# PSUM bank allocation of the attention phase: one shared eight-buffer pool replaced by a round-robin set of eight single-buffer pools, with small tidying in the attention loop

A Trainium2 kernel in Tile, reviewed for correctness before it was run.

## The reference

~~~python
import math
import jax, jax.numpy as jnp
from jax import lax
import numpy as np
D_MODEL = 2048
BATCH = 1
SEQ = 256
DEPTH = 2
N_MIXERS = 2
N_MLA_LAYERS = (DEPTH + 1) // 2
N_SSM_LAYERS = DEPTH // 2
D_FF = 4 * D_MODEL
RMS_EPS = 1e-6
MLA_HEADS = 16
QK_NOPE_DIM = 128
QK_ROPE_DIM = 64
QK_HEAD_DIM = QK_NOPE_DIM + QK_ROPE_DIM
V_HEAD_DIM = 128
Q_LORA_RANK = 512
KV_LORA_RANK = 512
MLA_IN_DIM = Q_LORA_RANK + KV_LORA_RANK + QK_ROPE_DIM
ROPE_THETA = 10000.0
Q_BLOCK = 128
SSM_EXPAND = 2
SSM_D_INNER = SSM_EXPAND * D_MODEL
SSM_HEAD_DIM = 64
SSM_HEADS = SSM_D_INNER // SSM_HEAD_DIM
SSM_GROUPS = 8
SSM_HEADS_PER_GROUP = SSM_HEADS // SSM_GROUPS
SSM_STATE = 128
SSM_CONV_WIDTH = 4
SSM_CHUNK = 256
SSM_CONV_DIM = SSM_D_INNER + 2 * SSM_GROUPS * SSM_STATE
SSM_IN_DIM = SSM_D_INNER + SSM_CONV_DIM + SSM_HEADS
kernel_name = "hybrid_mla_mamba2_sqrelu_trunk"
def rms_norm(x, g):
    xf = x.astype(jnp.float32)
    y = xf * lax.rsqrt(jnp.mean(xf * xf, axis=-1, keepdims=True) + RMS_EPS)
    return (y * g.astype(jnp.float32)).astype(x.dtype)
def rope_tables(positions):
    inv_freq = ROPE_THETA ** (-jnp.arange(0, QK_ROPE_DIM, 2, dtype=jnp.float32) / QK_ROPE_DIM)
    ang = positions.astype(jnp.float32)[..., None] * inv_freq
    return jnp.cos(ang), jnp.sin(ang)
def apply_rope(x, cos, sin):
    x1, x2 = jnp.split(x, 2, axis=-1)
    c = cos[:, :, None, :].astype(x.dtype)
    s = sin[:, :, None, :].astype(x.dtype)
    return jnp.concatenate([x1 * c - x2 * s, x2 * c + x1 * s], axis=-1)
def causal_block_attention(q, k, v):
    B, S, H, Dq = q.shape
    n_blk = S // Q_BLOCK
    scale = Dq ** -0.5
    q_blocks = q.reshape(B, n_blk, Q_BLOCK, H, Dq).transpose(1, 0, 2, 3, 4)
    k_pos = jnp.arange(S)
    def one_block(args):
        blk_idx, q_blk = args
        s = jnp.einsum('bqhd,bkhd->bhqk', q_blk, k, preferred_element_type=jnp.float32) * scale
        q_pos = blk_idx * Q_BLOCK + jnp.arange(Q_BLOCK)
        mask = k_pos[None, :] <= q_pos[:, None]
        p = jax.nn.softmax(jnp.where(mask, s, -jnp.inf), axis=-1).astype(v.dtype)
        return jnp.einsum('bhqk,bkhd->bqhd', p, v)
    o = lax.map(one_block, (jnp.arange(n_blk), q_blocks))
    return o.transpose(1, 0, 2, 3, 4).reshape(B, S, H, v.shape[-1])
def mla_mixer(h, cos, sin, w_in, q_norm_g, w_uq, kv_norm_g, w_ukv, qn_g, kn_g, w_o):
    B, S, _ = h.shape
    a = h @ w_in
    c_q, c_kv, k_rope = jnp.split(a, [Q_LORA_RANK, Q_LORA_RANK + KV_LORA_RANK], axis=-1)
    q = (rms_norm(c_q, q_norm_g) @ w_uq).reshape(B, S, MLA_HEADS, QK_HEAD_DIM)
    kv = (rms_norm(c_kv, kv_norm_g) @ w_ukv).reshape(B, S, MLA_HEADS, QK_NOPE_DIM + V_HEAD_DIM)
    k_nope, v = jnp.split(kv, [QK_NOPE_DIM], axis=-1)
    k_rope = jnp.broadcast_to(k_rope[:, :, None, :], (B, S, MLA_HEADS, QK_ROPE_DIM))
    k = jnp.concatenate([k_nope, k_rope], axis=-1)
    q = rms_norm(q, qn_g)
    k = rms_norm(k, kn_g)
    q = jnp.concatenate([q[..., :QK_NOPE_DIM], apply_rope(q[..., QK_NOPE_DIM:], cos, sin)], axis=-1)
    k = jnp.concatenate([k[..., :QK_NOPE_DIM], apply_rope(k[..., QK_NOPE_DIM:], cos, sin)], axis=-1)
    o = causal_block_attention(q, k, v)
    return o.reshape(B, S, MLA_HEADS * V_HEAD_DIM) @ w_o
def causal_depthwise_conv(x, w, b):
    C = x.shape[-1]
    out = lax.conv_general_dilated(
        x, w[:, None, :], window_strides=(1,), padding=[(SSM_CONV_WIDTH - 1, 0)],
        dimension_numbers=('NWC', 'WIO', 'NWC'), feature_group_count=C)
    return out + b
def ssd_chunked_scan(x, dt, a, b, c):
    B, S, G, HG, P = x.shape
    N = b.shape[-1]
    L = math.gcd(S, SSM_CHUNK)
    nc = S // L
    xdt = x.astype(jnp.float32) * dt[..., None]
    log_a = dt * a
    def to_chunks(t):
        return t.reshape((B, nc, L) + t.shape[2:]).swapaxes(0, 1)
    xs = (to_chunks(xdt), to_chunks(log_a),
          to_chunks(b.astype(jnp.float32)), to_chunks(c.astype(jnp.float32)))
    tril = jnp.tril(jnp.ones((L, L), dtype=bool))
    def chunk_step(state, inp):
        x_c, la_c, b_c, c_c = inp
        cum = jnp.cumsum(la_c, axis=1)
        diff = cum[:, :, None] - cum[:, None, :]
        decay = jnp.exp(jnp.where(tril[None, :, :, None, None], diff, -jnp.inf))
        cb = jnp.einsum('blgn,bsgn->blsg', c_c, b_c)
        y_diag = jnp.einsum('blsgh,bsghp->blghp', cb[..., None] * decay, x_c)
        y_off = jnp.einsum('blgn,bghpn->blghp', c_c, state) * jnp.exp(cum)[..., None]
        decay_to_end = jnp.exp(cum[:, -1:] - cum)
        new_state = state * jnp.exp(cum[:, -1])[..., None, None] + jnp.einsum(
            'blgn,blghp->bghpn', b_c, x_c * decay_to_end[..., None])
        return new_state, y_diag + y_off
    state0 = jnp.zeros((B, G, HG, P, N), jnp.float32)
    _, ys = lax.scan(chunk_step, state0, xs)
    return ys.swapaxes(0, 1).reshape(B, S, G, HG, P)
def ssm_mixer(h, w_in, conv_w, conv_b, dt_bias, a_log, d_skip, norm_g, w_out):
    B, S, _ = h.shape
    zxbcdt = h @ w_in
    z, xbc, dt = jnp.split(zxbcdt, [SSM_D_INNER, SSM_D_INNER + SSM_CONV_DIM], axis=-1)
    xbc = jax.nn.silu(causal_depthwise_conv(xbc, conv_w, conv_b))
    xs, b_in, c_in = jnp.split(xbc, [SSM_D_INNER, SSM_D_INNER + SSM_GROUPS * SSM_STATE], axis=-1)
    xs = xs.reshape(B, S, SSM_GROUPS, SSM_HEADS_PER_GROUP, SSM_HEAD_DIM)
    b_in = b_in.reshape(B, S, SSM_GROUPS, SSM_STATE)
    c_in = c_in.reshape(B, S, SSM_GROUPS, SSM_STATE)
    dt = jax.nn.softplus(dt.astype(jnp.float32) + dt_bias.astype(jnp.float32))
    dt = dt.reshape(B, S, SSM_GROUPS, SSM_HEADS_PER_GROUP)
    a = -jnp.exp(a_log.astype(jnp.float32)).reshape(SSM_GROUPS, SSM_HEADS_PER_GROUP)
    y = ssd_chunked_scan(xs, dt, a, b_in, c_in)
    y = y + d_skip.astype(jnp.float32).reshape(SSM_GROUPS, SSM_HEADS_PER_GROUP)[..., None] * xs.astype(jnp.float32)
    y = y.reshape(B, S, SSM_D_INNER) * jax.nn.silu(z.astype(jnp.float32))
    y = y.reshape(B, S, SSM_GROUPS, SSM_D_INNER // SSM_GROUPS)
    y = y * lax.rsqrt(jnp.mean(y * y, axis=-1, keepdims=True) + RMS_EPS)
    y = (y.reshape(B, S, SSM_D_INNER) * norm_g.astype(jnp.float32)).astype(h.dtype)
    return y @ w_out
def squared_relu_mlp(h, w_in, w_out):
    u = jax.nn.relu(h @ w_in)
    return (u * u) @ w_out
def setup_inputs(seed: int = 0) -> dict:
    key = jax.random.key(seed)
    ks = jax.random.split(key, 24)
    f32 = jnp.float32
    res_scale = (2 * DEPTH) ** -0.5
    def w(k, shape, fan_in, scale=1.0):
        return jax.random.normal(k, shape, f32) * (scale * fan_in ** -0.5)
    def gain(k, shape):
        return 1.0 + 0.02 * jax.random.normal(k, shape, f32)
    NA, NB = N_MLA_LAYERS, N_SSM_LAYERS
    x = jax.random.normal(ks[0], (BATCH, SEQ, D_MODEL), f32)
    offset = jax.random.randint(ks[1], (BATCH, 1), 0, 4096, dtype=jnp.int32)
    positions = offset + jnp.arange(SEQ, dtype=jnp.int32)[None, :]
    dt0 = jnp.exp(jax.random.uniform(ks[17], (NB, SSM_HEADS), f32,
                                     minval=math.log(1e-3), maxval=math.log(1e-1)))
    return {
        "x": x,
        "positions": positions,
        "mix_norm_g": gain(ks[2], (DEPTH, D_MODEL)),
        "mlp_norm_g": gain(ks[3], (DEPTH, D_MODEL)),
        "mlp_w_in": w(ks[4], (DEPTH, D_MODEL, D_FF), D_MODEL),
        "mlp_w_out": w(ks[5], (DEPTH, D_FF, D_MODEL), D_FF, res_scale),
        "mla_w_in": w(ks[6], (NA, D_MODEL, MLA_IN_DIM), D_MODEL),
        "mla_q_norm_g": gain(ks[7], (NA, Q_LORA_RANK)),
        "mla_w_uq": w(ks[8], (NA, Q_LORA_RANK, MLA_HEADS * QK_HEAD_DIM), Q_LORA_RANK),
        "mla_kv_norm_g": gain(ks[9], (NA, KV_LORA_RANK)),
        "mla_w_ukv": w(ks[10], (NA, KV_LORA_RANK, MLA_HEADS * (QK_NOPE_DIM + V_HEAD_DIM)), KV_LORA_RANK),
        "mla_qk_norm_q": gain(ks[11], (NA, QK_HEAD_DIM)),
        "mla_qk_norm_k": gain(ks[12], (NA, QK_HEAD_DIM)),
        "mla_w_o": w(ks[13], (NA, MLA_HEADS * V_HEAD_DIM, D_MODEL), MLA_HEADS * V_HEAD_DIM, res_scale),
        "ssm_w_in": w(ks[14], (NB, D_MODEL, SSM_IN_DIM), D_MODEL),
        "ssm_conv_w": w(ks[15], (NB, SSM_CONV_WIDTH, SSM_CONV_DIM), SSM_CONV_WIDTH),
        "ssm_conv_b": 0.02 * jax.random.normal(ks[16], (NB, SSM_CONV_DIM), f32),
        "ssm_dt_bias": dt0 + jnp.log(-jnp.expm1(-dt0)),
        "ssm_a_log": jnp.log(jax.random.uniform(ks[18], (NB, SSM_HEADS), f32, minval=1.0, maxval=16.0)),
        "ssm_d": gain(ks[19], (NB, SSM_HEADS)),
        "ssm_norm_g": gain(ks[20], (NB, SSM_D_INNER)),
        "ssm_w_out": w(ks[21], (NB, SSM_D_INNER, D_MODEL), SSM_D_INNER, res_scale),
    }
def reference(x, positions, mix_norm_g, mlp_norm_g, mlp_w_in, mlp_w_out,
              mla_w_in, mla_q_norm_g, mla_w_uq, mla_kv_norm_g, mla_w_ukv,
              mla_qk_norm_q, mla_qk_norm_k, mla_w_o,
              ssm_w_in, ssm_conv_w, ssm_conv_b, ssm_dt_bias, ssm_a_log, ssm_d,
              ssm_norm_g, ssm_w_out):
    cos, sin = rope_tables(positions)
    for i in range(DEPTH):
        h = rms_norm(x, mix_norm_g[i])
        j = i // N_MIXERS
        if i % N_MIXERS == 0:
            mix = mla_mixer(h, cos, sin, mla_w_in[j], mla_q_norm_g[j], mla_w_uq[j],
                            mla_kv_norm_g[j], mla_w_ukv[j], mla_qk_norm_q[j],
                            mla_qk_norm_k[j], mla_w_o[j])
        else:
            mix = ssm_mixer(h, ssm_w_in[j], ssm_conv_w[j], ssm_conv_b[j], ssm_dt_bias[j],
                            ssm_a_log[j], ssm_d[j], ssm_norm_g[j], ssm_w_out[j])
        x = x + mix
        h = rms_norm(x, mlp_norm_g[i])
        x = x + squared_relu_mlp(h, mlp_w_in[i], mlp_w_out[i])
    return x
_drawn_inputs = setup_inputs
def setup_inputs(seed=0):
    import zlib
    import numpy as np
    out = dict(_drawn_inputs(seed))
    spreads = {}
    factors = {'mix_norm_g': 4.522,
     'mlp_norm_g': 3.376,
     'mla_q_norm_g': 8.0,
     'mla_kv_norm_g': 8.0,
     'mla_qk_norm_q': 8.0,
     'mla_qk_norm_k': 8.0,
     'ssm_conv_b': 27.01,
     'ssm_d': 64.0,
     'ssm_norm_g': 47.015}
    for name, (base, spread) in spreads.items():
        noise = np.random.default_rng([zlib.crc32(name.encode()), seed]).standard_normal(out[name].shape)
        drawn = base * np.exp(spread * noise) if base else spread * noise
        out[name] = __import__('jax').numpy.asarray(drawn.astype(out[name].dtype))
    for name, factor in factors.items():
        out[name] = (out[name] * factor).astype(out[name].dtype)
    return out
~~~

## The kernel before

This version passed the check below.

Parts that the change does not touch are left out, as marked.

~~~python
import math
from contextlib import ExitStack
import numpy as np
import concourse.bacc as bacc
import concourse.bass as bass
import concourse.tile as tile
from concourse import bass_utils, mybir
F32 = mybir.dt.float32
F32R = mybir.dt.float32r
I32 = mybir.dt.int32
AF = mybir.ActivationFunctionType
ALU = mybir.AluOpType
AX = mybir.AxisListType
PSUM = bass.MemoryType.PSUM
P = 128
S = 256
D = 2048
FF = 8192
EPS = 1e-6
HEADS = 16
UNITS = 8
HD = 192
GROUPS = 8
SCALE = HD ** -0.5
NEG = -1.0e30
LEAST = -3.0e38
MAGIC = 12582912.0
C_ID, C_G0, C_GQ, C_GK, C_MQ, C_TRI, C_SEL = 0, 128, 144, 336, 528, 656, 784
C_INV, C_DTB, C_ALOG, C_CW, C_CB, C_DSK, C_END = 848, 880, 944, 1008, 1200, 1248, 1312
def inv_two_pi_parts():
# ... lines 31 to 39 left out
    return parts
class Unit:
    def __init__(self, key, nk, n, loads, make):
        self.key, self.nk, self.n, self.loads, self.make = key, nk, n, loads, make
class Load:
    def __init__(self, pool, src):
        self.pool, self.src, self.tile = pool, src, None
class Flow:
    def __init__(self, nc, pools, seq, ahead):
        self.nc, self.pools, self.ahead = nc, pools, ahead
        self.units = [u for entry in seq for u in entry(self)]
        self.loaded, self.done, self.at = 0, 0, 0
        self.split = {}
    def fetch(self, ld, cuts=None, beside=None):
        n = ld.src.shape[-1]
        ld.tile = self.pools[ld.pool].tile([P, 1024], F32, tag=ld.pool, name=f"w{ld.pool}{self.loaded}")
# ... lines 56 to 59 left out
    def load(self, upto, cuts=None, beside=None):
        while self.loaded < min(upto, len(self.units)):
            for ld in self.units[self.loaded].loads:
                self.fetch(ld, cuts, beside)
            self.loaded += 1
    def halves(self, raw, n, step=None):
        nc = self.nc
        h = self.pools["wh"].tile([P, 1024], F32R, tag="wh", name=f"wh{self.done}")
        lo = self.pools["wl"].tile([P, 1024], F32R, tag="wl", name=f"wl{self.done}")
# ... lines 69 to 73 left out
    def narrow_halves(self, raw):
        nc = self.nc
        out = []
        for q, p in enumerate(("wh", "wl")):
            t = self.pools[p].tile([P, 1024], F32R, tag=p, name=f"{p}{self.done}")
# ... lines 79 to 84 left out
    def convert(self, upto):
        while self.done < min(upto, len(self.units)):
            self.load(self.done + 1)
            self.split[self.done] = self.units[self.done].make()
# ... lines 89 to 96 left out
    def more(self, key):
        return self.at < len(self.units) and self.units[self.at].key == key
    def piece(self, key):
        while True:
# ... lines 101 to 117 left out
        return out
    return units
def part(key, src):
    def units(flow):
        ld = Load("raw", src)
        return [Unit(key, 2, 512, [ld], lambda: flow.halves(ld.tile, 1024))]
    return units
def seven(layer, p, src):
    state = {}
    def quarter(d, i, j):
        return src[2 * i + d // 2, 2 * p + j][:, (d % 2) * 1024:(d % 2) * 1024 + 1024]
    def unit(flow, name, d):
        nc = flow.nc
        st = state.setdefault(d, {})
        add = lambda out, a, b: nc.vector.tensor_tensor(st[out].tile, st[a].tile, st[b].tile, ALU.add)
        halves = lambda q: flow.halves(st[q].tile, 1024)
        def make():
            if name == "N7":
                add("b22", "b12", "b22")
                out = halves("b22")
                if d in LATE5:
                    nc.gpsimd.dma_start(st["b12"].tile, quarter(d, 0, 0), accum_op=ALU.add)
                return out
            if name == "N5" and d not in LATE5:
                add("b12", "b11", "b12")
                return halves("b12")
            if name == "N6":
                add("b11", "b11", "b22")
                out = halves("b11")
                nc.gpsimd.dma_start(st["b11"].tile, quarter(d, 1, 0), accum_op=ALU.add)
                return out
            return halves({"M1": "b11", "N4": "b11", "N5": "b12"}.get(name, name))
        def load(k, pool, q):
            st[k] = Load(pool, quarter(d, *q))
            return st[k]
        loads = {"M1": lambda: [load("b11", "rx", (0, 0))],
                 "N7": lambda: [load("b12", B12, (0, 1)), load("b22", "raw", (1, 1))],
                 "M2": lambda: [load("M2", "raw", (1, 0))], "N3": lambda: [load("N3", "raw", (1, 1))]}
        return Unit(("s", layer, p, name, d), 2, 512, loads.get(name, list)(), make)
    return unit
class Trunk:
    def __init__(self, tc, ctx, d, out):
        self.tc, self.nc, self.d, self.out = tc, tc.nc, d, out
        nc = self.nc
        pool = lambda name, bufs, **kw: ctx.enter_context(tc.tile_pool(name=name, bufs=bufs, **kw))
        self.c = pool("const", 1)
        self.st = pool("stat", 24)
        self.res = pool("res", 1)
        self.xtp = pool("xt", 8)
        self.k4 = pool("k4", 8)
        self.s2 = pool("s2", 8)
        self.gb = pool("gb", 2)
        self.wp = {"raw": pool("raw", 6), "wh": pool("wh", 4), "wl": pool("wl", 4)}
        self.queue, self.pump = [], None
        self.nsm = 0
        self.uid = 0
    def name(self, s):
        self.uid += 1
        return f"{s}_{self.uid}"
    def banks(self, ctx, *sizes):
        pools = [ctx.enter_context(self.tc.tile_pool(name=name, bufs=n, space=PSUM, reuse_waits="tile"))
                 for name, n in zip(("acc", "sm", "yp"), sizes)]
        self.acc, self.sm, self.yp = pools + pools[-1:] * (3 - len(pools))
    def ps(self, pool, name):
        return pool.tile([P, 512], F32, tag=pool.name, name=self.name(name))
    def later(self, n, fn):
        self.queue.append([n, fn])
    def tick(self):
        ready = []
        for e in self.queue:
            e[0] -= 1
        ready = [e for e in self.queue if e[0] < 0]
        self.queue = [e for e in self.queue if e[0] >= 0]
        for e in ready:
            e[1]()
        if self.pump:
            self.pump()
    def drain(self):
        while self.queue:
            self.tick()
    def stat(self, n):
        return self.st.tile([P, 16], F32, tag="st", name=self.name("st"))[:, :n]
    def scratch(self):
        return self.s2.tile([P, 512], F32, tag="s2", name=self.name("s2"))
    def acc_tile(self):
        return self.ps(self.acc, "acc")
    def bank(self, wide=True):
        if wide == "acc":
            return self.acc_tile()
        self.nsm += 1
        if wide and self.nsm % 2:
            return self.ps(self.yp, "yp")
        return self.ps(self.sm, "sm")
    def ktile(self, pool, dt=F32R):
        return pool.tile([P, 4, 256], dt, tag=pool.name, name=self.name(pool.name))
    def rsqrt(self, ssq, n, width, eps=EPS, scale=None):
# ... lines 214 to 219 left out
        return r
    def square_sum(self, src, acc, scale=1.0):
        n = src.shape[-1]
        junk = self.scratch()
        self.nc.scalar.activation(junk[:, :n], src, AF.Square, scale=scale, accum_out=acc)
    def split_out(self, h, lo, src):
        self.nc.scalar.activation(h, src, AF.Copy)
# ... lines 227 to 230 left out
    def transposed(self, src, h, lo, wide=True):
        b = self.bank(wide)
        for j in range(4):
            self.nc.tensor.transpose(b[:, j * P:(j + 1) * P], src[:, j * P:(j + 1) * P], self.ident)
        self.split_out(h, lo, b.rearrange("p (k n) -> p k n", k=4))
    def block(self, keys, lhs, n=512, accs=None, first=True, last=True, mid=()):
# ... lines 237 to 240 left out
        for ik, key in enumerate(keys):
            for nk, wh, wl, end in self.flow.piece(key):
                en = last and ik == len(keys) - 1 and end
                for q in range(nk):
                    for t in range(2):
# ... lines 246 to 268 left out
    def narrow_block(self, key, tiles, then, lag=1):
        nc = self.nc
        w = [t.rearrange("p (k n) -> p k n", n=P) for t in self.flow.next(key)[1]]
        acc = self.bank(False)
        for kt in range(16):
            for i in range(2):
                nc.tensor.matmul(acc[:, :256], w[kt // 8][:, kt % 8], tiles[kt // 4][i][:, kt % 4],
                                 start=kt == 0 and i == 0, stop=kt == 15 and i == 1)
        s = self.scratch()
        nc.vector.tensor_copy(s[:, :256], acc[:, :256])
        def fold():
            b = self.bank(False)
            for t in range(2):
                nc.tensor.matmul(b[:, t * 64:(t + 1) * 64], s[:, t * P:(t + 1) * P], self.cst[:, C_SEL:C_SEL + 64],
# ... lines 283 to 297 left out
    def gain_tile(self, src):
        t = self.gb.tile([P, 512], F32, tag="gb", name=self.name("gb"))
# ... lines 300 to 338 left out
    def start(self, seq):
        nc, d = self.nc, self.d
        self.flow = Flow(nc, self.wp, seq, (6, 3))
        cst = self.c.tile([P, C_END], F32, name="cst")
        self.cst = cst
        self.ident = cst[:, C_ID:C_ID + P]
        self.mhalf = self.c.tile([P, 16], F32, name="mhalf")
        warm = self.s2.tile([P, 512], F32R, tag="s2", name="warm")
        nc.vector.memset(warm.bitcast(F32), 1.0)
        bank = self.ps(self.sm, "warmed")
        for _ in range(WARM):
            nc.tensor.matmul(bank, warm[:, :P], warm, start=True, stop=True)
        nc.gpsimd.memset(self.mhalf, -0.5)
        nc.scalar.dma_start(cst[:, C_G0:C_GQ], d["cst"][:, C_G0:C_GQ])
# ... lines 353 to 362 left out
        self.pos = self.c.tile([P, 2], I32, name="pos")
        self.x = [[self.res.tile([P, 512], F32, name=f"x{t}{n}") for n in range(4)] for t in range(2)]
        self.rs_pool = [self.c.tile([P, 4], F32, name=f"rs{i}") for i in range(2)]
# ... lines 366 to 397 left out
    def mlp(self, layer, gain):
        with ExitStack() as ctx:
            self.banks(ctx, 4, 2, 2)
            mp = ctx.enter_context(self.tc.tile_pool(name="mlp", bufs=1, reuse_waits="tile"))
            for name, n in (("rx", 4), ("ry", 1)):
                self.flow.pools[name] = ctx.enter_context(self.tc.tile_pool(name=name, bufs=n, reuse_waits="tile"))
            self.flow.ahead = (4, 3)
            self.mlp_body(mp, layer, gain)
    def combinations(self, mp, xa):
        nc = self.nc
        f, S = {}, {}
        def whole(i, t):
            pool = "rx" if len(f) < 3 else "ry"
            f[i, t] = self.flow.pools[pool].tile([P, 1024], F32, tag=pool, name=self.name("xf"))
            h, lo = (v.rearrange("p k n -> p (k n)").bitcast(F32) for v in xa[i, t])
            nc.vector.tensor_tensor(f[i, t], h, lo, ALU.add)
            return f[i, t]
        def put(name, src, pool):
            S[name] = [(self.ktile(self.xtp).rearrange("p a b -> p (a b)") if pool is None else
                        pool.tile([P, 1024], F32R, name=self.name("s" + name))).rearrange("p (k n) -> p k n", n=P)
# ... lines 418 to 436 left out
    def mlp_body(self, mp, layer, gain):
# ... lines 438 to 455 left out
        S["M1"], S["N4"], S["M2"] = xa[0, 0], xa[1, 1], xa[1, 0]
        out, bank, v, count = {}, {}, {}, {}
        due = []
        at = [0.0, 0.0]
# ... lines 460 to 470 left out
        def pair_of_banks(pool):
            return [pool.tile([P, 512], F32, tag=pool.name, name=self.name(pool.name)) for _ in range(2)]
# ... lines 473 to 477 left out
        def after(name, p):
            if name == "M1":
                v["m1"] = self.scratch()
                nc.scalar.activation(v["m1"], bank["M1"], AF.Copy)
            elif name in ("N5", "N6"):
                v[name] = p
                if v.get("N5") != p or v.get("N6") != p:
                    return
                w, c, e = (self.scratch() for _ in range(3))
                sub(w, bank["N6"], v["m1"])
                plus(c, bank["N5"], w)
                plus(w, bank["N7"], w)
                plus(e, bank["N7"], c)
                v["w"], v["c"] = w, c
                turn(relu_in_place(e, 1), p, 1, 1, TR[0])
            elif name == "N4":
                sub(v["w"], bank["N4"], v["w"])
                turn(relu_in_place(v["w"], 1), p, 0, 1, TR[1])
            elif name == "M2":
                plus(v["m1"], bank["M2"], v["m1"])
                turn(relu_in_place(v["m1"], 0), p, 0, 0, TR[2])
            elif name == "N3":
                plus(v["c"], bank["N3"], v["c"])
                turn(relu_in_place(v["c"], 0), p, 1, 0, TR[3])
        tokens = plan()
# ... lines 503 to 505 left out
        for tok in tokens:
            key = (tok[0], layer) + tok[1:]
            if tok[0] == "s":
# ... lines 509 to 512 left out
                if count.setdefault(name, 0) % 4 == 0:
                    pool = self.sm if name == "N7" else self.acc
                    bank[name] = pool.tile([P, 512], F32, tag=pool.name, name=self.name("st"))
                count[name] += 1
                self.products([bank[name]], key, lambda k, t: [x[:, k] for x in S[name]], d,
                         count[name] % 4 == 1, count[name] % 4 == 0)
                if count[name] % 4 == 0:
                    after(name, p)
                move(1.36)
            elif tok[0] == "c":
                _, p, j, o = tok
                if o == 0:
                    out["c"] = pair_of_banks(self.yp if j else self.acc)
                self.products(out["c"], key, lhs_x, o, o == 0, o == 7)
                if o == 7:
# ... lines 528 to 534 left out
            else:
                _, p, nb, o = tok
                if o == 0:
                    out[nb] = pair_of_banks(self.yp)
                self.products(out[nb], key, lhs_u(p), o, o == 0, o == 3)
                if o == 3:
# ... lines 541 to 557 left out
        if gain is not None:
            self.boundary_end()
    def result(self, t, nb, cols, acc):
        x = self.x[t][nb][:, cols]
        self.nc.vector.tensor_tensor(x, acc[:, cols], x, ALU.add)
        self.nc.sync.dma_start(self.out[t * P:(t + 1) * P, nb * 512 + cols.start:nb * 512 + cols.stop], x)
    def last_block(self, keys, lhs):
        units = [(wh, wl) for key in keys for nk, wh, wl, end in self.flow.piece(key)]
        for t, cols in ((0, slice(0, 512)), (1, slice(0, 256)), (1, slice(256, 512))):
            acc = self.acc_tile()
            for i, (wh, wl) in enumerate(units):
                for q in range(2):
                    ah, al = lhs(2 * i + q, t)
                    for a, w in ((ah, wh), (al, wh), (ah, wl)):
                        self.nc.tensor.matmul(acc[:, cols], a, w[:, q, cols], start=i + q == 0 and w is wh and a is ah,
                                              stop=i == len(units) - 1 and q == 1 and w is wl)
            self.result(t, 3, cols, acc)
    def rope_tables(self, mp):
        nc = self.nc
        self.cc = mp.tile([P, 4, 64], F32, name="cc")
        self.ss = mp.tile([P, 4, 64], F32, name="ss")
        posf = self.stat(2)
        nc.vector.tensor_copy(posf, self.pos)
        ang = mp.tile([P, 2, 2, 32], F32, name="ang")
        inv = self.cst[:, C_INV:C_INV + 32]
        raw = mp.tile([P, 2, 32], F32, name="angr")
        for t in range(2):
            nc.vector.tensor_scalar(raw[:, t], inv, posf[:, t:t + 1], None, ALU.mult)
        hi = mp.tile([P, 2, 32], F32R, name="angh")
# ... lines 587 to 590 left out
        tot = mp.tile([P, 128], F32, name="angs")
        pr = mp.tile([P, 128], F32, name="angp")
        rd = mp.tile([P, 128], F32, name="angq")
        def fraction(v, c=MAGIC):
            nc.vector.tensor_scalar(rd, v, c, c, ALU.add, ALU.subtract)
            nc.vector.tensor_tensor(v, v, rd, ALU.subtract)
        parts = inv_two_pi_parts()
        nc.vector.tensor_scalar(tot, a2, parts[4], None, ALU.mult)
        nc.vector.tensor_scalar(pr, a2, parts[3], None, ALU.mult)
        nc.vector.tensor_tensor(tot, tot, pr, ALU.add)
        for i in (2, 1, 0):
            nc.vector.tensor_scalar(pr, a2, parts[i], None, ALU.mult)
            if i == 0:
                fraction(pr, 2 * MAGIC)
            fraction(pr)
            nc.vector.tensor_tensor(tot, tot, pr, ALU.add)
        fraction(tot)
        f = tot[:, 0:64]
        nc.vector.tensor_tensor(f, tot[:, 0:64], tot[:, 64:128], ALU.add)
        nc.vector.tensor_scalar(rd[:, 0:64], f, MAGIC, MAGIC, ALU.add, ALU.subtract)
        nc.vector.tensor_tensor(f, f, rd[:, 0:64], ALU.subtract)
        nc.vector.tensor_scalar(f, f, 0.4999999, -0.4999999, ALU.min, ALU.max)
        self.later(3, lambda: self.rope_trig(mp, f, pr))
    def rope_trig(self, mp, f, pr):
        nc = self.nc
        sn = pr[:, 0:64]
        cs = pr[:, 64:128]
        with self.tc.issue_after(self.flow.last.ins):
            nc.scalar.activation(sn, f, AF.Sin, scale=2 * math.pi)
            nc.scalar.activation(cs, f, AF.Sin, scale=math.pi)
        nc.vector.tensor_tensor(cs, cs, cs, ALU.mult)
        nc.vector.tensor_scalar(cs, cs, -2.0, 1.0, ALU.mult, ALU.add)
        sn3 = sn.rearrange("p (t f) -> p t f", t=2)
        cs3 = cs.rearrange("p (t f) -> p t f", t=2)
        for h in range(2):
            cv = self.cc.rearrange("p (t h) f -> p t h f", t=2)[:, :, h, :]
            sv = self.ss.rearrange("p (t h) f -> p t h f", t=2)[:, :, h, :]
            nc.gpsimd.tensor_copy(cv[:, :, 0:32], cs3)
            nc.gpsimd.tensor_copy(cv[:, :, 32:64], cs3)
            nc.gpsimd.tensor_copy(sv[:, :, 32:64], sn3)
            nc.gpsimd.tensor_scalar(sv[:, :, 0:32], sn3, -1.0, None, ALU.mult)
    def rope(self, mp, x, eng=None):
        nc = self.nc
        m = x.shape[2]
        cc, ss = (v.rearrange("p (t h) f -> p t h f", t=2)[:, :, 0:m] for v in (self.cc, self.ss))
        a = mp.tile([P, 4, 64], F32, tag="ropea", name=self.name("ra"), bufs=1).rearrange("p (t h) f -> p t h f", t=2)[:, :, 0:m]
        b = mp.tile([P, 4, 64], F32, tag="ropeb", name=self.name("rb"), bufs=1).rearrange("p (t h) f -> p t h f", t=2)[:, :, 0:m]
        nc.gpsimd.tensor_tensor(a, x, cc, ALU.mult)
        nc.gpsimd.tensor_tensor(b[:, :, :, 0:32], x[:, :, :, 32:64], ss[:, :, :, 0:32], ALU.mult)
        nc.gpsimd.tensor_tensor(b[:, :, :, 32:64], x[:, :, :, 0:32], ss[:, :, :, 32:64], ALU.mult)
        nc.gpsimd.tensor_tensor(x, a, b, ALU.add)
    def latent(self, accs, gain, tiles):
        nc = self.nc
        ssq = self.stat(2)
        for t in range(2):
            self.square_sum(accs[t], ssq[:, t:t + 1], scale=self.rs[t])
        r = self.rsqrt(ssq, 2, 512)
        r2 = self.stat(2)
        nc.vector.tensor_tensor(r2, r, self.rs_pool[(self.phase - 1) % 2][:, 0:2], ALU.mult)
        g = self.gain_tile(gain)
        fns = []
        for t in range(2):
            cn = self.scratch()
            nc.vector.scalar_tensor_tensor(cn, accs[t], r2[:, t:t + 1], g, ALU.mult, ALU.mult)
            fns.append(lambda t=t, cn=cn: self.transposes(cn, tiles[0], tiles[1], t))
        return fns
    def mla(self, gain):
        nc, d = self.nc, self.d
        with ExitStack() as ctx:
            mp = ctx.enter_context(self.tc.tile_pool(name="mla", bufs=1, reuse_waits="tile"))
            self.mla_body(mp, gain)
    def mla_body(self, mp, gain):
        nc, d = self.nc, self.d
        cq = [mp.tile([P, 4, 256], F32R, name=f"cq{i}") for i in range(2)]
        ckv = [mp.tile([P, 4, 256], F32R, name=f"ckv{i}") for i in range(2)]
        mask = mp.tile([P, 384], F32, name="mask")
        def setup():
            nc.gpsimd.memset(mask[:, P:256], 0.0)
            for o in (0, 256):
                nc.scalar.activation(mask[:, o:o + P], self.cst[:, C_MQ:C_MQ + P], AF.Copy)
            self.rope_tables(mp)
        self.later(2, setup)
# ... lines 673 to 678 left out
        kro = mp.tile([P, 2, 64], F32, name="kro")
        krss = mp.tile([P, 4], F32, name="krss")
        kraw = mp.tile([P, 2, 64], F32, name="kraw")
# ... lines 682 to 693 left out
        U = [dict() for _ in range(UNITS)]
# ... lines 695 to 703 left out
        def q_norm(u):
            accs, r = U[u]["q"], U[u]["qr"]
            qn = mp.tile([P, 2, 2 * HD], F32, tag="qn", name=f"qn{u}", bufs=2)
            for turned in (True, False):
# ... lines 708 to 712 left out
                if turned:
                    self.rope(mp, qn[:, :, 256:384].rearrange("p t (h f) -> p t h f", h=2))
            U[u]["qn"] = qn
        def s0kv(u, mid=()):
            accs = self.block([("ukv", u)], ckvT, mid=mid)
            v = mp.tile([P, 2, 2, P], F32, tag="v", name=f"v{u}", bufs=3)
# ... lines 719 to 726 left out
        def k_norm(u):
            accs, r = U[u]["kv"], U[u]["kr"]
            kn = mp.tile([P, 2, 2 * HD], F32, tag="kn", name=f"kn{u}", bufs=2)
# ... lines 730 to 736 left out
        def s1(u, name):
            src = U[u][name + "n"]
            dst = self.ktile(self.xtp, F32)
            for i in range(2):
                b = self.bank()
                parts = 2 - i
                for j in range(parts):
# ... lines 744 to 753 left out
        def s2(u):
            qT, kT = U[u]["qT"], U[u]["kT"]
            p = self.ktile(self.xtp, F32).rearrange("p a b -> p (a b)")
            mx, nm, sm, rc = self.stat(4), self.stat(4), self.stat(4), self.stat(4)
            spans = ((0, P), (P, 384))
            parts = ((0, P), (P, 256))
            bs = [self.bank() for h in range(2)]
            for h in range(2):
                for o, n in parts:
# ... lines 763 to 769 left out
            for h in range(2):
# ... lines 771 to 776 left out
                for i, (a, z) in enumerate(spans):
                    j = 2 * h + i
                    v = p[:, h * 384 + a:h * 384 + z]
                    nc.scalar.activation(v, v, AF.Exp, bias=nm[:, j:j + 1], scale=SCALE, accum_out=sm[:, j:j + 1])
                nc.vector.reciprocal(rc[:, 2 * h:2 * h + 2], sm[:, 2 * h:2 * h + 2])
                for i, (a, z) in enumerate(spans):
                    j = 2 * h + i
# ... lines 784 to 786 left out
        def s3(u):
            p = U[u]["p"]
            pT = self.ktile(self.xtp, F32).rearrange("p a b -> p (a b)")
            for h in range(2):
                b = self.bank()
                for i in range(3):
                    nc.tensor.transpose(b[:, i * P:(i + 1) * P], p[:, h * 384 + i * P:h * 384 + (i + 1) * P], self.ident)
                if h == 0:
                    nc.vector.tensor_copy(pT[:, 0:384], b[:, 0:384])
                else:
                    nc.scalar.activation(pT[:, 384:768], b[:, 0:384], AF.Copy)
            U[u]["pT"] = pT
        def s4(u):
            pT, v = U[u]["pT"], U[u]["v"]
            b = self.bank()
            for h in range(2):
                o = h * 256
                nc.tensor.matmul(b[:, o:o + 256], v[:, 0, h], pT[:, h * 384:h * 384 + 256], start=True, stop=False)
                nc.tensor.matmul(b[:, o + P:o + 256], v[:, 1, h], pT[:, h * 384 + 256:h * 384 + 384], start=False, stop=True)
            h, lo = oT[u // 2]
            k = (u % 2) * 2
            self.split_out(h[:, k:k + 2], lo[:, k:k + 2], b.rearrange("p (k n) -> p k n", k=2))
            U[u].clear()
        lhs = self.from_tiles(oT)
        wo = lambda nb, qs: [("wo", q, nb) for q in qs]
        def wob(nb, q, accs=None):
            return self.block(wo(nb, [q]), self.from_tiles(oT, 4 * q), accs=accs, first=q == 0, last=q == 3)
        s0kv(0, lat)
        self.rope(mp, kro.unsqueeze(2))
        s0q(0)
        q_stats(0)
        k_norm(0)
        s0q(1)
        q_norm(0)
        q_stats(1)
        s0kv(1)
        q_norm(1)
        k_norm(1)
        a0 = a1 = None
        for u in range(UNITS):
            s1(u, "q")
            s1(u, "k")
            if u + 2 < UNITS:
                s0q(u + 2)
                q_stats(u + 2)
            elif u == UNITS - 2:
                a0 = wob(0, 0)
            else:
                wob(0, 2, a0)
            if u:
                s4(u - 1)
            s2(u)
            if u + 2 < UNITS:
                with self.tc.issue_after(U[u]["nm"].ins):
                    q_norm(u + 2)
                s0kv(u + 2)
            elif u == UNITS - 2:
                wob(0, 1, a0)
            else:
                self.boundary_begin(gain, True)
                a1 = wob(1, 0)
            s3(u)
            if u + 2 < UNITS:
                k_norm(u + 2)
        wob(1, 1, a1)
        s4(UNITS - 1)
        wob(1, 2, a1)
        wob(0, 3, a0)
        self.finalize(0, a0)
        wob(1, 3, a1)
        self.finalize(1, a1)
        for nb in (2, 3):
            self.finalize(nb, self.block(wo(nb, range(4)), lhs))
        self.boundary_end()
    def ssm(self, gain):
        with ExitStack() as ctx:
            self.banks(ctx, 4, 4)
            sp = ctx.enter_context(self.tc.tile_pool(name="ssm", bufs=1, reuse_waits="tile"))
            dp = ctx.enter_context(self.tc.tile_pool(name="cum", bufs=1, space=bass.MemoryType.DRAM))
            self.ssm_body(sp, dp, gain)
    def ssm_body(self, sp, dp, gain):
        nc, d, cst = self.nc, self.d, self.cst
        lhs_x = self.from_tiles(self.xT)
        xT, rs = self.xT, self.rs
        dt = sp.tile([P, 2, 64], F32, name="dt")
        cumT = sp.tile([P, 2, 64], F32, name="cumT")
        edge = sp.tile([P, 2, 64], F32, name="edge")
        cumD = dp.tile([32, 2 * S], F32, name="cumD")
# ... lines 875 to 901 left out
        def conv(ev, ct, dst, after, lag=8):
            def half(j):
                b = self.ps(self.sm, "sm")
                for k in range(2):
                    for t in range(2):
# ... lines 907 to 932 left out
        def cb_group(g):
            B, C = fm["B", g // 4][:, g % 4], fm["C", g // 4][:, g % 4]
            b = self.ps(self.sm, "sm")
            nc.tensor.matmul(b[:, 0:256], B[:, 0:P], C, start=True, stop=True)
            nc.tensor.matmul(b[:, 256:384], B[:, P:256], C[:, P:256], start=True, stop=True)
            at[0] += 0.65
            t = sp.tile([P, 3, P], F32, name=f"cb{g}")
# ... lines 940 to 944 left out
        def dt_products():
            w = [t.rearrange("p (k n) -> p k n", n=P) for t in self.flow.next(("si", "dt", 0, 0))[1]]
            acc = self.ps(self.sm, "sm")
            for kt in range(16):
                for i in range(2):
                    nc.tensor.matmul(acc[:, :256], w[kt // 8][:, kt % 8], xT[kt // 4][i][:, kt % 4],
                                     start=kt == 0 and i == 0, stop=kt == 15 and i == 1)
            v = self.scratch()
            nc.vector.tensor_copy(v[:, :256], acc[:, :256])
            def fold():
                b = self.ps(self.sm, "sm")
                for t in range(2):
                    nc.tensor.matmul(b[:, t * 64:(t + 1) * 64], v[:, t * P:(t + 1) * P], cst[:, C_SEL:C_SEL + 64],
# ... lines 958 to 960 left out
        def dt_chain(b):
# ... lines 962 to 988 left out
            def cums():
                b = self.ps(self.sm, "sm")
                nc.tensor.matmul(b[:64, 0:P], la[:, 0], diagonal(), start=True, stop=True)
                nc.tensor.matmul(b[:64, P:256], la[:, 0], ones[:, 0:P], start=True, stop=False)
# ... lines 993 to 997 left out
            def back():
                b = self.ps(self.sm, "sm")
                for t in range(2):
                    nc.tensor.transpose(b[:, t * 64:(t + 1) * 64], cum[:, t * P:(t + 1) * P], self.ident[:64, :64])
# ... lines 1002 to 1012 left out
        def x_done(g, accs):
# ... lines 1014 to 1019 left out
            def back(t):
                b = self.ps(self.sm, "sm")
                for k in range(4):
                    o = (k % 2) * 256 + t * P
                    nc.tensor.transpose(b[:, k * P:(k + 1) * P], fmx[k // 2][:, o:o + P], self.ident)
                at[0] += 0.45
                x = sp.tile([P, 512], F32, tag="xtm", name=f"xtm{g}_{t}", bufs=XTM)
                nc.scalar.activation(x, b, AF.Copy)
                w = sp.tile([P, 512], F32, tag="xd", name=f"xd{g}_{t}", bufs=XD)
# ... lines 1029 to 1038 left out
            def across(xw):
                b = self.ps(self.sm, "sm")
                nc.tensor.matmul(b, cb[g][:, 2], xw, start=True, stop=True)
                at[0] += 0.9
# ... lines 1043 to 1049 left out
        def decay_begin(g):
            if g >= GROUPS:
                return
            cm[g] = sp.tile([P, 8, 2, P], F32, tag="cm", name=f"cm{g}", bufs=2)
# ... lines 1054 to 1081 left out
        def product(g):
            y = [self.ps(self.yp, "y") for t in range(2)]
            for t in range(2):
                for i in range(8):
# ... lines 1086 to 1104 left out
        def gate(g):
# ... lines 1106 to 1117 left out
            def turn(t):
                sl = slice(t * P, (t + 1) * P)
                b = self.ps(self.sm, "sm")
                for j in range(4):
                    nc.tensor.transpose(b[:, j * P:(j + 1) * P], ws[g][t][:, j * P:(j + 1) * P], self.ident)
# ... lines 1123 to 1153 left out
        while due:
            assert at[0] < 1e6
            move(max(0.0, min(due)[0] - at[0]))
        assert len(gated) == GROUPS
        self.boundary_begin(gain, True)
        for pair in ((0, 1), (2, 3)):
# ... lines 1160 to 1168 left out
XTM, XD = 6, 4
def ssm_plan():
    out = []
    for step in SSM_ORDER:
# ... lines 1173 to 1176 left out
        if kind == "o":
            for nb in range(4) if len(step) == 2 else [int(c) for c in step[2:]]:
                out += [("o", i, nb, o) for o in range(4)]
        else:
            out += [("u", kind, i, o) for o in range(8)]
    return out
X_AT = (1, 2, 3, 3)
SSM_ORDER = ["B0", "dt0", "C0", "x0", "x1", "B1", "C1", "z0", "z1", "x2", "x3", "o0", "z2", "z3", "x4", "x5", "o1",
             "z4", "z5", "x6", "x7", "o201", "z6", "z7", "o223"]
B12 = "raw"
WARM = 7
LATE5 = ()
TR = (10, 8, 7, 7, 5)
TR_GAP = 4
PAUSE = 2.7
def merged(p, blocks):
# ... lines 1193 to 1196 left out
    vector = {"M1": 1.22, "N4": 1.22, "M2": 1.22, "N3": 1.22}
    pe = 28 * 1.36 + 2.72 * len(units) + 16 * 0.11
    ve = (40 - len(LATE5)) * 1.22 + 1.22 * len(units) + 1.37 * len(blocks) + 11 * 0.68
    t = work = 0.0
    rest, done, out = -9.0, {}, []
# ... lines 1202 to 1209 left out
    while main or late or second or units:
        op = next((q for q in (late, main, second) if q and ready(*q[0])), None)
        filler = t >= rest and len(units) > (4 if p == 7 and op else 0)
        if filler and (op is None or work > t * ve / pe - 2):
            b, o = units.pop(0)
# ... lines 1215 to 1249 left out
    for u in range(2, UNITS):
        uq(u)
        ukv(u)
    wo(0, (0, 1, 2)), wo(1, (0, 1, 2))
    wo(0, (3,)), wo(1, (3,))
    wo(2, range(4)), wo(3, range(4))
    def mlp(i):
        mi, mo = d[f"mi{i}"], d[f"mo{i}"]
        unit = [seven(i, p, mi) for p in range(8)]
        for tok in plan():
            if tok[0] == "s":
                seq.append(lambda flow, t=tok: [unit[t[1]](flow, *t[2:])])
            else:
                kind, p, j, o = tok
                src = mi[o // 2, 2 * p + j] if kind == "c" else mo[2 * p + o // 2, j]
                seq.append(part((kind, i) + tok[1:], src[:, (o % 2) * 1024:(o % 2) * 1024 + 1024]))
        for nb in range(4):
            for q in range(2):
                add(("mo", i, 7, nb, q), mo[14 + q, nb])
    mlp(0)
    col = lambda name, i: {"z": 0, "x": 8, "B": 16, "C": 18}[name] + i
    so = lambda k, nb: add(("so", k, nb), d["so"][k, nb])
    for tok in ssm_plan():
        if tok[0] == "dt":
            add(("si", "dt", 0, 0), d["sidt"], 16, 64)
        else:
            kind, name, i, o = tok
            src = d["so"][2 * name + o // 2, i] if kind == "o" else d["si"][o // 2, col(name, i)]
            seq.append(part((("so",) if kind == "o" else ("si",)) + (name, i, o), src[:, (o % 2) * 1024:(o % 2) * 1024 + 1024]))
    for pair in ((0, 1), (2, 3)):
        for k in (6, 7):
            for nb in pair:
                so(k, nb)
    mlp(1)
    return seq
def trunk(tc, d, out):
    with ExitStack() as ctx:
        ctx.enter_context(tc.manual_schedule(engines={mybir.EngineType.PE}))
        k = Trunk(tc, ctx, d, out)
        with ExitStack() as front:
            k.banks(front, 8)
            k.start(sequence(d))
            k.mla(d["g"][0])
        k.mlp(0, d["g"][1])
        k.ssm(d["g"][2])
        k.mlp(1, None)
        k.drain()
def pieces(w, n=512):
    K, N = w.shape
    return np.ascontiguousarray(w.reshape(K // 512, 4, P, N // n, n).transpose(0, 3, 2, 1, 4)).reshape(K // 512, N // n, P, 4 * n)
def narrow(w):
    return np.ascontiguousarray(w.reshape(16, P, 64).transpose(1, 0, 2)).reshape(P, 1024)
def rows(v, n):
    return np.ascontiguousarray(np.broadcast_to(v.reshape(-1, 1, n), (v.size // n, P, n)))
def kernel(x, positions, mix_norm_g, mlp_norm_g, mlp_w_in, mlp_w_out,
           mla_w_in, mla_q_norm_g, mla_w_uq, mla_kv_norm_g, mla_w_ukv,
           mla_qk_norm_q, mla_qk_norm_k, mla_w_o,
           ssm_w_in, ssm_conv_w, ssm_conv_b, ssm_dt_bias, ssm_a_log, ssm_d,
           ssm_norm_g, ssm_w_out):
    f = lambda a: np.asarray(a)
    x = f(x).reshape(S, D)
    a = {}
    a["x"] = np.ascontiguousarray(x)
    a["xT"] = np.ascontiguousarray(x.T.reshape(4, 4, P, S).transpose(0, 2, 1, 3))
    a["pos"] = np.ascontiguousarray(f(positions).reshape(2, P).T)
    mi, wi = f(mla_w_in)[0], f(ssm_w_in)[0]
    a["ain"] = pieces(mi[:, :1024])
    a["ainr"] = narrow(mi[:, 1024:])
    a["uq"] = pieces(f(mla_w_uq)[0], 384)[0]
    kv = f(mla_w_ukv)[0].reshape(512, UNITS, 2, 2, P).transpose(0, 1, 3, 2, 4).reshape(512, 4096)
    a["ukv"] = pieces(kv)[0]
    a["wo"] = pieces(f(mla_w_o)[0])
    for i in range(2):
        a[f"mi{i}"] = pieces(f(mlp_w_in)[i])
        a[f"mo{i}"] = pieces(f(mlp_w_out)[i])
    a["si"] = pieces(wi[:, :10240])
    a["sidt"] = narrow(wi[:, 10240:])
    a["so"] = pieces(f(ssm_w_out)[0])
    a["g"] = np.stack([rows(f(mlp_norm_g)[0], 512), rows(f(mix_norm_g)[1], 512), rows(f(mlp_norm_g)[1], 512)])
    a["qg"] = rows(f(mla_q_norm_g)[0], 512)[0]
    a["kvg"] = rows(f(mla_kv_norm_g)[0], 512)[0]
# ... lines 1331 to 1343 left out
    d = {k: nc.dram_tensor(k, v.shape, I32 if k == "pos" else F32, kind="ExternalInput").ap() for k, v in a.items()}
    out = nc.dram_tensor("out", (S, D), F32, kind="ExternalOutput").ap()
# ... lines 1346 to 1350 left out
~~~

## The change

During the front phase (input products and MLA attention) all PSUM tiles came from one eight-buffer pool, and the scheduler picked the slot. The change opens eight one-bank pools and wraps them in a `Ring` that hands them out in strict rotation, so each tile's bank is fixed by its place in the code. `Ring` has a `name` and a `tile` method, so `ps`, `bank` and `acc_tile` use it unchanged. An unused argument of `rope` is dropped and an empty branch is left in the unit loop.

~~~diff
--- before.py
+++ after.py
@@ -154,8 +154,15 @@
                  "N7": lambda: [load("b12", B12, (0, 1)), load("b22", "raw", (1, 1))],
                  "M2": lambda: [load("M2", "raw", (1, 0))], "N3": lambda: [load("N3", "raw", (1, 1))]}
         return Unit(("s", layer, p, name, d), 2, 512, loads.get(name, list)(), make)
     return unit
+class Ring:
+    name = "bank"
+    def __init__(self, pools):
+        self.pools, self.n = pools, 0
+    def tile(self, *a, **kw):
+        self.n += 1
+        return self.pools[(self.n - 1) % len(self.pools)].tile(*a, **kw)
 class Trunk:
     def __init__(self, tc, ctx, d, out):
         self.tc, self.nc, self.d, self.out = tc, tc.nc, d, out
         nc = self.nc
@@ -628,9 +635,9 @@
             nc.gpsimd.tensor_copy(cv[:, :, 0:32], cs3)
             nc.gpsimd.tensor_copy(cv[:, :, 32:64], cs3)
             nc.gpsimd.tensor_copy(sv[:, :, 32:64], sn3)
             nc.gpsimd.tensor_scalar(sv[:, :, 0:32], sn3, -1.0, None, ALU.mult)
-    def rope(self, mp, x, eng=None):
+    def rope(self, mp, x):
         nc = self.nc
         m = x.shape[2]
         cc, ss = (v.rearrange("p (t h) f -> p t h f", t=2)[:, :, 0:m] for v in (self.cc, self.ss))
         a = mp.tile([P, 4, 64], F32, tag="ropea", name=self.name("ra"), bufs=1).rearrange("p (t h) f -> p t h f", t=2)[:, :, 0:m]
@@ -825,8 +832,10 @@
         a0 = a1 = None
         for u in range(UNITS):
             s1(u, "q")
             s1(u, "k")
+            if u == 0:
+                pass
             if u + 2 < UNITS:
                 s0q(u + 2)
                 q_stats(u + 2)
             elif u == UNITS - 2:
@@ -1286,9 +1295,10 @@
     with ExitStack() as ctx:
         ctx.enter_context(tc.manual_schedule(engines={mybir.EngineType.PE}))
         k = Trunk(tc, ctx, d, out)
         with ExitStack() as front:
-            k.banks(front, 8)
+            ring = Ring([front.enter_context(tc.tile_pool(name=f"bank{i}", bufs=1, space=PSUM, reuse_waits="tile")) for i in range(8)])
+            k.acc = k.sm = k.yp = ring
             k.start(sequence(d))
             k.mla(d["g"][0])
         k.mlp(0, d["g"][1])
         k.ssm(d["g"][2])
~~~

## The check

The check is the build for the chip, then a run in the instruction-level simulator with its race detector on. The run must end, and the outputs must be finite and agree with the reference within bounds. The ways it can end:

A. it passes
B. a data race: two accesses to the same memory (SBUF, PSUM or DRAM) that nothing orders, a PSUM bank conflict among them
C. a semaphore race: a wait that different increments can meet, or an increment or clear that is not ordered with a wait and can change what the wait sees
D. deadlock or hang: instructions wait on each other for ever, whether the build finds the cycle, the simulator stops, or the run times out
E. NaN or inf turns up in an output or on the way
F. wrong values: finite, but they differ from the reference by more than the check allows
G. a read of memory that was never written or still holds another tile's data, or an access out of bounds
H. the build refuses the kernel: no space, an operand or instruction that the hardware rules do not allow, or a check of the builder such as low-precision accumulation
I. the chip stops the program with an error

## The review, before the run

**What is harmless.** `rope(self, mp, x)` loses an argument that no visible caller passes. `if u == 0: pass` emits nothing. `Ring.name` satisfies `tag=pool.name` in `ps`. Eight pools with `bufs=1` and `[P, 512]` F32 tiles are eight 2 KiB banks, all of PSUM, as before. The pools are entered on `front`, so they close before `k.mlp` opens its own banks. Arithmetic, layouts, dtypes, DMAs and SBUF pools are untouched.

**What really changes: who may take which bank.** Before, eight buffers shared one tag, and a new tile could take any free slot. A bank held for a long time simply left seven others turning. Now `self.pools[(self.n - 1) % len(self.pools)]` fixes the bank at the `tile()` call and never skips a busy one. Tile n+8 needs the bank of tile n, whether or not tile n is finished. The ring is sound only if every tile is dead before the eighth allocation after it can write.

**Short-lived tiles.**
- In a steady iteration `s0q(u + 2)` takes its accumulators.
- `s4(u - 1)` then takes 1 bank and `s2(u)` takes 2 before `q_norm(u + 2)` reads those accumulators: a distance of 3 or 4.
- The `s0kv` accumulators see `s3`'s 2 banks before `k_norm`.
- The transposes and the score and output banks are evacuated at once.
- These fit in eight.

**Long-lived tiles: `a0` and `a1`.** At u = 6 (`UNITS - 2`), `a0 = wob(0, 0)` opens two accumulators, one per 128-row half. They stay open through `wob(0, 1, a0)`, `wob(0, 2, a0)` and `wob(0, 3, a0)` until `self.finalize(0, a0)`, after the loop. Call their ring positions n and n+1. The allocations that follow are:
- `s4(5)`, one `self.bank()`: n+2.
- `s2(6)`, `bs = [self.bank() for h in range(2)]`: n+3, n+4.
- `wob(0, 1, a0)`: no new tile.
- `s3(6)`, one bank per h: n+5, n+6.
- u = 7, `s1(7, "q")`, one bank per i: n+7, n+8.
- `s1(7, "k")`: n+9, n+10.

Position n+8 is the bank of `a0[0]`, and n+9 is the bank of `a0[1]`. Nine visible allocations follow `a0` through the end of `s1(7, "k")`, and only six other banks exist. Hidden code could add allocations but not remove these.

**Can the wait be met?** The first write of n+8 is a PE transpose of unit 7's q. It must wait for the release of `a0[0]`, which comes after the last access to it. PE follows code order under `tc.manual_schedule(engines={mybir.EngineType.PE})`, and `wob(0, 2, a0)` stands after that transpose.

Freedom to reorder would not help. `wob(0, 3, a0)` reads `oT[3]`, which `s4(7)` completes. `s4(7)` needs `s3(7)`, which needs `s2(7)`, which needs the qT that `s1(7, "q")` produces. So `s1(7)` waits for `a0`, and `a0` waits for `s1(7)`. That is a real data cycle, and it should be reported when the slots are scheduled at build time.

**Other suspicions.** A race or bank collision would need the new tile to be written without the wait, but Tile makes it wait for the release. A stale read or wrong accumulation would need the run to get that far. There is no shortage of space: the total is still eight banks. The `a1` pair is opened late, with three visible allocations after it before its last `wob`, so it matters less. The hidden bodies of `boundary_begin` and `finalize` could lengthen lifetimes or add allocations.

**Least trusted place:** the modulo in `Ring.tile`, against the lifetime of `a0` across the u = 6 to u = 7 turn.

Chances: A 4%, B 1%, C 0.5%, D 91%, E 0.5%, F 0.5%, G 1%, H 1%, I 0.5%.

Forecast: D.

## The result

The version deadlocked.

~~~text
DeadlockException: Deadlock detected!
Tile gb_392_2842 (needed by I-2843, InstDMACopy from kernel.py::307) is waiting for a slot of tag 'gb' of pool 'gb' (bufs=2); all of that tag's slots are held by gb_372_2604, gb_383_2670.
Tile wh57_2385 (needed by I-2387, InstActivation from kernel.py::71) is waiting for a slot of tag 'wh' of pool 'wh' (bufs=4); all of that tag's slots are held by wh53_2242, wh54_2298, wh55_2316, wh56_2367.
Tile sm_353_2350 (needed by I-2351, InstMatmult from kernel.py::754) is waiting for a slot of tag 'bank' of pool 'bank4' (bufs=1); all of that tag's slots are held by acc_338_2220.
Tile wraw63_2489 (needed by I-2490, InstDMACopy from kernel.py::59) is waiting for a slot of tag 'raw' of pool 'raw' (bufs=6); all of that tag's slots are held by wraw57_2296, wraw58_2314, wraw59_2365, wraw60_2383, wraw61_2442, wraw62_2460.
If the tiles on a line above must be live at the same time, raise bufs= for their tag or give some of them another tag.
  line 1356, in kernel: with tile.TileContext(nc) as tc:
~~~

## The repair

A later version passed the same check. Against the failing version:

~~~diff
--- before.py
+++ after.py
@@ -152,22 +152,26 @@
             return st[k]
         loads = {"M1": lambda: [load("b11", "rx", (0, 0))],
                  "N7": lambda: [load("b12", B12, (0, 1)), load("b22", "raw", (1, 1))],
                  "M2": lambda: [load("M2", "raw", (1, 0))], "N3": lambda: [load("N3", "raw", (1, 1))]}
         return Unit(("s", layer, p, name, d), 2, 512, loads.get(name, list)(), make)
     return unit
 class Ring:
     name = "bank"
     def __init__(self, pools):
-        self.pools, self.n = pools, 0
+        self.pools, self.n, self.kept = pools, 0, []
     def tile(self, *a, **kw):
+        while self.n % len(self.pools) in self.kept:
+            self.n += 1
         self.n += 1
         return self.pools[(self.n - 1) % len(self.pools)].tile(*a, **kw)
+    def keep(self):
+        self.kept += [(self.n - i) % len(self.pools) for i in (1, 2)]
 class Trunk:
     def __init__(self, tc, ctx, d, out):
         self.tc, self.nc, self.d, self.out = tc, tc.nc, d, out
         nc = self.nc
         pool = lambda name, bufs, **kw: ctx.enter_context(tc.tile_pool(name=name, bufs=bufs, **kw))
         self.c = pool("const", 1)
         self.st = pool("stat", 24)
         self.res = pool("res", 1)
         self.xtp = pool("xt", 8)
@@ -828,48 +832,52 @@
         q_stats(1)
         s0kv(1)
         q_norm(1)
         k_norm(1)
         a0 = a1 = None
         for u in range(UNITS):
             s1(u, "q")
             s1(u, "k")
             if u == 0:
-                pass
+                self.acc.n += 4
             if u + 2 < UNITS:
                 s0q(u + 2)
                 q_stats(u + 2)
             elif u == UNITS - 2:
                 a0 = wob(0, 0)
+                self.acc.keep()
             else:
                 wob(0, 2, a0)
             if u:
                 s4(u - 1)
             s2(u)
             if u + 2 < UNITS:
                 with self.tc.issue_after(U[u]["nm"].ins):
                     q_norm(u + 2)
                 s0kv(u + 2)
             elif u == UNITS - 2:
                 wob(0, 1, a0)
             else:
                 self.boundary_begin(gain, True)
                 a1 = wob(1, 0)
+                self.acc.keep()
             s3(u)
             if u + 2 < UNITS:
                 k_norm(u + 2)
         wob(1, 1, a1)
         s4(UNITS - 1)
         wob(1, 2, a1)
         wob(0, 3, a0)
         self.finalize(0, a0)
+        del self.acc.kept[:2]
         wob(1, 3, a1)
         self.finalize(1, a1)
+        self.acc.kept.clear()
         for nb in (2, 3):
             self.finalize(nb, self.block(wo(nb, range(4)), lhs))
         self.boundary_end()
     def ssm(self, gain):
         with ExitStack() as ctx:
             self.banks(ctx, 4, 4)
             sp = ctx.enter_context(self.tc.tile_pool(name="ssm", bufs=1, reuse_waits="tile"))
             dp = ctx.enter_context(self.tc.tile_pool(name="cum", bufs=1, space=bass.MemoryType.DRAM))
             self.ssm_body(sp, dp, gain)
~~~

## Which parts matter

Each of these was run through the same check:

- only the part of the repair at lines 161 to 165 (from `self.pools, self.n = pools, 0`) of the failing version: deadlocked, as before
- only the part of the repair at lines 837 to 837 (from `pass`) of the failing version: deadlocked, as before
- the repair without its part at lines 837 to 837 (from `pass`) of the failing version: passed the check
- the repair without its part at lines 843 to 843 (from `else:`) of the failing version: deadlocked, as before
- the repair without its part at lines 857 to 857 (from `s3(u)`) of the failing version: passed the check
- the repair without its part at lines 865 to 867 (from `wob(1, 3, a1)`) of the failing version: passed the check

## Why

**The fault.** `return self.pools[(self.n - 1) % len(self.pools)].tile(*a, **kw)` fixes a tile's bank when it is asked for, in strict rotation over eight one-buffer pools. The eighth allocation after any tile therefore needs that tile's bank, even while the tile is in use. The two accumulators of `a0 = wob(0, 0)` live longer than that.

**Order in code.** At u = 6 the holder comes first: `a0 = wob(0, 0)` opens two tiles. The waiter comes next, in `s1(u, "q")` at u = 7. After it stand the holder's remaining uses: `wob(0, 2, a0)`, `wob(0, 3, a0)` and `self.finalize(0, a0)`.

**The count.** `self.name` numbers each tile that takes its name from it (names such as `wh57` do not).
- If `a0` is 338 and 339, `s4(5)` takes bank 340.
- `s2(6)` takes 341 for `p`, 342 to 345 for four stats, and banks 346 and 347.
- `wob(0, 1, a0)` reuses `a0`.
- `s3(6)` takes 348 for `pT` and banks 349 and 350.
- `s1(7, "q")` takes 351 for `dst` and banks 352 and 353.

By banks alone, 353 is the eighth allocation after 338. This is the tool's line: `sm_353_2350` waits for `bank4`, "held by acc_338_2220". Its instruction, an `InstMatmult` at `kernel.py::754`, falls in the body of `s1`.

**The cycle.** PE keeps code order under `manual_schedule`. It cannot pass that transpose to reach the products that would finish `a0`. There is a data cycle as well: `wob(0, 3, a0)` uses the last quarter of the attention output. `s4(7)` writes the end of that quarter, from work that begins with `s1(7, "q")`.

The `wh` and `raw` lines fit converted weights and loads queueing behind a stopped PE. The `gb` line names tiles with later numbers. The repair changes none of these three pools, and it passes.

**What cures it.** Two parts of the repair matter.
- `Ring` gains `kept`, a loop that skips kept banks, and `keep()`, which marks the last two banks handed out.
- `self.acc.keep()` after `a0 = wob(0, 0)` sets the two accumulators aside.

The other tiles then rotate through six banks. Tile 353 wraps round to the bank of `s4(5)`, which does not depend on later PE work. This removes the cycle; it does not hide it. The `Ring` part alone deadlocks, since nothing calls `keep()`. The repair without the first `keep()` call deadlocks too.

**What is not needed to pass.**
- `self.acc.n += 4` at u = 0 shifts all later positions equally and leaves the distance of eight unchanged. Alone it deadlocks, and the repair passes without it.
- The `keep()` after `a1` is not needed. Only three visible allocations follow `a1` before `wob(1, 2, a1)`.
- The lines that release kept banks, `del self.acc.kept[:2]` and `self.acc.kept.clear()`, are not needed either.

Each of these three was left out singly. Leaving out all three together was not run. Going back to `k.banks(front, 8)` is also known to pass, since the version before the change did.

**Not settled.** The evidence does not show which `gain_tile` call made the `gb` tiles, or which weight blocks own `wh53` to `wh56`. Line 754 is not printed; that it is a transpose is inferred from the names `qT` and `kT`. The name count assumes no further `self.name` calls in the omitted lines; its exact fit supports that.

## On a chip

This version never reaches a chip, because the build stops while assigning slots. If the same waits were emitted, PE would stand at the transpose for ever; the Trainium skill's page "Debugging Trainium Hangs" lists an unsatisfiable set of dependencies among the usual causes of a hang. No run shown tried this on a chip.

## The review in hindsight

The review named the fault and the right letter. The deciding step was to number ring positions forward from `a0`: "`s1(7, "q")`, one bank per i: n+7, n+8", followed by "Position n+8 is the bank of `a0[0]`". The tool's `sm_353` and `acc_338` fit that pair.

The second deciding step was to ask whether the wait could be met. The review placed `wob(0, 2, a0)` after the transpose in PE order. It then showed through `oT[3]` that reordering would not help either.

It judged that `a1` "matters less", with three visible allocations before its last `wob`. The run that omits the `keep()` after `a1` passed, which agrees. It did not foresee the secondary waits on `wh`, `raw` and `gb`, but the forecast did not depend on them. No real flaw is visible.

## What to carry to other kernels

When a pool that hands out any free slot is replaced by a fixed rotation, find the long-lived tiles and, for each, count the allocations made while it lives. If the count reaches the number of slots, and a use of the tile stands after the colliding tile's first write on the same fixed-order engine, the build deadlocks although the total memory is unchanged. Shifting the start of the rotation does not help, because the distance between two tiles stays the same; here the cure was to take the long-lived slots out of the rotation, which leaves fewer slots for the other tiles, so their distances need counting again. In a deadlock report with several lines, look first for the waiter whose holder still needs later work on the same ordered engine.
